# A change to a kernel

A Trainium2 kernel in raw Bass. Each change is traced through the code before it is run; then its result is given, and at the end why.

## The inputs

From the reference program:

~~~python
D_MODEL = 1024
BATCH = 1
SEQ = 256
DEPTH = 1
D_MIX = D_MODEL
D_ATT = D_MIX // 2
ATT_HEAD_DIM = 64
ATT_HEADS = D_ATT // ATT_HEAD_DIM
D_MLSTM = D_MIX - D_ATT
MLSTM_HEADS = 4
MLSTM_HEAD_DIM = D_MLSTM // MLSTM_HEADS
IN_WIDTH = 3 * D_ATT + 4 * D_MLSTM + 2 * MLSTM_HEADS
MOBA_BLOCK = 256
MOBA_TOPK = 3
MOBA_Q_CHUNK = 32
ROPE_THETA = 10000.0
MLSTM_CHUNK = 128
CONV_WIDTH = 4
N_GROUPS = 4
EXPERTS_PER_GROUP = 8
N_EXPERTS = N_GROUPS * EXPERTS_PER_GROUP
TOP_K_EXPERTS = 2
D_EXPERT = 512
MOE_BLOCK_ROWS = 256
NORM_EPS = 1e-6
NEG_INF = -1e30
DEPTH_2 = 2
N_MEM = 256
EPS = 1e-6
SEQ_WIDTH = 2 * D_MODEL
XA_HEADS = 4
XA_HEAD_DIM = D_MODEL // XA_HEADS
XA_WIDTH = XA_HEADS * XA_HEAD_DIM
MIX_WIDTH = SEQ_WIDTH + XA_WIDTH
GLA_HEADS = 4
GLA_DK = (D_MODEL // 2) // GLA_HEADS
GLA_DV = SEQ_WIDTH // GLA_HEADS
GLA_RANK = 16
GLA_TAU = 16.0
GLA_CHUNK = 64
S5_GROUP = 16
S5_GROUPS = SEQ_WIDTH // S5_GROUP
S5_STATE = 64
S5_CHUNK = 128
S5_DT_MIN = 1e-3
S5_DT_MAX = 1e-1
def setup_inputs(seed=0):
    out = dict(first_inputs(seed))
    for name, value in second_inputs(seed + 1).items():
        if name != "x":
            out[name + "_2"] = value
    return out
def setup_inputs(seed=0):
    import zlib
    import numpy as np
    out = dict(_drawn_inputs(seed))
    spreads = {}
    factors = {'norm1_g': 5.428,
     'conv_b': 8.0,
     'attn_out_g': 7.101,
     'mlstm_out_g': 8.0,
     'norm2_g': 3.912,
     'b_rg': 8.0,
     'b_re': 7.808,
     'norm_w_2': 3.109,
     'mem_norm_w_2': 8.0,
     'gla_gate_bias_2': 2.916,
     'gla_out_norm_w_2': 6.811,
     's5_lam_re_2': 200.0,
     's5_b_glu_2': 64.0,
     'final_norm_w_2': 22.489,
     's5_lam_im_2': 25.304,
     's5_log_step_2': 27.68,
     's5_b_re_2': 35.664,
     's5_b_im_2': 35.544,
     's5_c_re_2': 35.08,
     's5_c_im_2': 35.136}
    for name, (base, spread) in spreads.items():
        noise = np.random.default_rng([zlib.crc32(name.encode()), seed]).standard_normal(out[name].shape)
        drawn = base * np.exp(spread * noise) if base else spread * noise
        out[name] = jnp.asarray(drawn.astype(out[name].dtype))
    for name, factor in factors.items():
        out[name] = (out[name] * factor).astype(out[name].dtype)
    return out
~~~

## The kernel

This version passes the check below. Parts that the changes do not touch are left out, as marked.

~~~python
from contextlib import ExitStack
import numpy as np
import concourse.bass as bass
from concourse import mybir
F32 = mybir.dt.float32
F32R = mybir.dt.float32r
BF16 = mybir.dt.bfloat16
I32 = mybir.dt.int32
U32 = mybir.dt.uint32
ALU = mybir.AluOpType
ACT = mybir.ActivationFunctionType
AX = mybir.AxisListType.X
# ... lines 13 to 20 left out
RING = 3
# ... lines 22 to 63 left out
class Core:
    def __init__(self, nc, ctx, dram):
        self.nc, self.ctx, self.dram = nc, ctx, dram
        self.ring = self.sb("ring", [P, RING, TILE])
# ... lines 68 to 76 left out
        self.ps = ctx.enter_context(nc.psum_tensor("ps", [P, 8, 512], F32))
        self.stage_sems = None
        self.landed = [self.sem(f"weights_landed_{j}") for j in range(RING)]
        self.tile_done = self.sem("tile_done")
# ... lines 81 to 108 left out
    def slot(self, n, k=8):
        return self.ring[:, n % RING, :].rearrange("p (k n) -> p k n", k=k)
    def wait_tile(self, pe, n):
        pe.wait_ge(self.landed[n % RING], 16 * (n // RING + 1))
# ... lines 113 to 117 left out
def stream(k, sp, used_from, used_to):
    n0, n1 = used_from + RING, min(used_to + RING, T_END)
    def load(n, j):
        sp.wait_ge(k.tile_done, n - (RING - 1))
        sp.dma_start(k.ring[:, j, :], k.dram["weights"][n]).then_inc(k.landed[j], 16)
    body = (n1 - n0) // RING
    if body > 1:
        with sp.Fori(0, body) as i:
            for j in range(RING):
                sp.wait_ge(k.tile_done, i * RING + (n0 + j - (RING - 1)))
                sp.dma_start(k.ring[:, (n0 + j) % RING, :],
                             k.dram["weights"][bass.ds(i * RING + (n0 + j), 1)].rearrange("a p n -> (a p) n")
                             ).then_inc(k.landed[(n0 + j) % RING], 16)
        n0 += body * RING
    for n in range(n0, n1):
        load(n, n % RING)
# ... lines 134 to 162 left out
class TwoBanks:
# ... lines 164 to 179 left out
    def done(self, p):
        return self.piece_done if self.tile(p) is None else self.k.tile_done
    def full(self, p):
        if self.tile(p) is not None:
            return self.k.tile_done, self.tile(p) + 1
        return self.piece_done, sum(self.tile(q) is None for q, _o in self.pieces[:self.at[p] + 1])
# ... lines 186 to 189 left out
    w, bank = k.slot(n), banks.bank(p)
# ... lines 191 to 205 left out
    w, bank = k.slot(TILE_OF[p]), banks.bank(p)
# ... lines 207 to 225 left out
def stage_mix(k, a):
    nc, d = k.nc, k.dram
    with ExitStack() as ctx:
# ... lines 229 to 245 left out
        t4 = r2[0:4, :].rearrange("p (i t) -> p i t", i=8)
# ... lines 247 to 254 left out
        logf, cum, b, pm, mt, tmp, one = (t4[:, i, :] for i in range(7))
# ... lines 256 to 259 left out
        names = ("small_in", "mix_const_in", "pos_in", "rows_in", "x_in", "mem_in", "w_gate_in", "cexp_ready", "crep_ready",
# ... lines 261 to 263 left out
                 "scored", "masked", "exp_done", "p_turned", "pT_ready", "pv_done", "conv_done", "conv_silu_done",
# ... lines 265 to 267 left out
        (small_in, mix_const_in, pos_in, rows_in, x_in, mem_in, wg_in, cexp_ready, crep_ready, x_summed,
         x_rstd_ready, x_scaled, x_turned, hT_ready, mem_summed, mem_rstd_ready, mem_scaled, mem_turned, memT_ready,
         angles_ready, tables_ready, f_ready, f_exp, q4_zeroed, m_ready, e_ready, quads_ready, rotated, qk_turned, qkT_ready,
         scored, masked, expd, p_turned, pT_ready, pv_done, conv_done, silu_done, a_bc, d_masked, d_exp, s_raw, s_ready,
# ... lines 272 to 281 left out
        with nc.Block() as block:
            @block.sync
            def _(sp):
                def tile(n):
                    if n >= RING:
                        sp.wait_ge(k.tile_done, n - (RING - 1))
                    sp.dma_start(k.ring[:, n % RING, :], d["weights"][n]).then_inc(k.landed[n % RING], 16)
                sp.dma_start(k.cols[:], d["cols"]).then_inc(small_in, 16)
                sp.dma_start(k.const[:], d["consts"]).then_inc(small_in, 16)
                for n in range(RING):
# ... lines 292 to 306 left out
            def _(pe):
# ... lines 308 to 344 left out
                def score(hp):
# ... lines 346 to 352 left out
                    last.then_inc(scored, 1)
# ... lines 354 to 438 left out
                def out_half(i):
                    pe.wait_ge(mixT_ready, i + 1)
                    for n in range(N_OUT):
                        k.wait_tile(pe, TILE_OF[f"O{n}"])
                        w = k.slot(TILE_OF[f"O{n}"])
                        for t in range(TT):
# ... lines 445 to 447 left out
                            if i:
                                last.then_inc(k.tile_done if t else o_part, 1)
# ... lines 450 to 557 left out
            def _(dve):
# ... lines 559 to 613 left out
                dve.tensor_tensor(logf, logf, tmp, ALU.subtract)
# ... lines 615 to 619 left out
                dve.tensor_tensor(b, ig, cum, ALU.subtract)
# ... lines 621 to 630 left out
                dve.tensor_tensor(sc[:, 2:3], total, sc[:, 0:1], ALU.subtract)
# ... lines 632 to 637 left out
                dve.tensor_tensor(one, tmp, mt, ALU.subtract)
                dve.tensor_tensor(a_rows[:], cum, mt, ALU.subtract)
# ... lines 640 to 653 left out
                for t in range(TT):
# ... lines 655 to 662 left out
                    dve.tensor_tensor(dst[:, :, 0, :], dst[:, :, 0, :], swp[:, :, 0, :], ALU.subtract)
# ... lines 664 to 667 left out
                def mask(hp):
                    dve.wait_ge(scored, hp + 1)
# ... lines 670 to 784 left out
                for n in range(N_OUT):
                    for t in range(TT):
                        if t == 0:
                            dve.wait_ge(o_part, n + 1)
                        else:
                            dve.wait_ge(k.tile_done, TILE_OF[f"O{n}"] + 1)
# ... lines 791 to 799 left out
def stage_route(k, a):
    with ExitStack() as ctx:
# ... lines 802 to 821 left out
        with k.nc.Block() as block:
            @block.sync
            def _(sp):
                def tile(n):
                    sp.wait_ge(k.tile_done, n - (RING - 1))
                    sp.dma_start(k.ring[:, n % RING, :], k.dram["weights"][n]).then_inc(k.landed[n % RING], 16)
# ... lines 828 to 832 left out
                for j in range(RING):
# ... lines 834 to 837 left out
                for n in range(T_END_FIRST - RING, T_END_FIRST):
                    sp.wait_ge(k.tile_done, n + 1)
                    load_expert(k, sp, a, 1, n % RING)
# ... lines 841 to 917 left out
            def _(dve):
# ... lines 919 to 935 left out
                for t in range(TT):
                    dve.max_index(gi[:, t, :], gm[:, t, :], g8[:, t, :])
                    dve.tensor_scalar(ge[:, t, :], a["logits"][:, t, 0:4], gm[:, t, 0:1], None, ALU.subtract)
# ... lines 939 to 960 left out
                dve.tensor_tensor(dl[:], et[:, :, 1], et[:, :, 0], ALU.subtract).then_inc(gap_ready, 1)
# ... lines 962 to 970 left out
                dve.tensor_tensor(rest[:], h_tm, a["h2"][:, :, 0, :], ALU.subtract).then_inc(rest_ready, 1)
# ... lines 972 to 990 left out
                dve.tensor_tensor(a["h2"][:, :, 2, :], rest[:], a["h2"][:, :, 1, :], ALU.subtract)
# ... lines 992 to 1005 left out
def stage_experts(k, a):
    S2, HALF = 2 * SLOTS, TILE // 2
    with ExitStack() as ctx:
# ... lines 1009 to 1017 left out
        landed, rings = a["expert_landed"], (a["ring2"], k.ring)
# ... lines 1019 to 1027 left out
        with k.nc.Block() as block:
            @block.sync
            def _(sp):
                n_pass = passes(sp)
                def load(b, step, tile):
                    for j in range(3):
                        sp.wait_ge(done, step * 3 + (j + 1 + DONE0))
                        for h in range(2):
                            at = slice(h * HALF, (h + 1) * HALF)
                            sp.dma_start(rings[b][:, j, at], tile(j)[:, at]).then_inc(landed[b][j][h], 16)
# ... lines 1038 to 1046 left out
                for n in range(T_END_FIRST, T_END_FIRST + RING):
                    sp.wait_ge(done, n_pass * (3 * N_EXP) + (n % RING + 1 - 3 + DONE0))
                    sp.dma_start(k.ring[:, n % RING, :], k.dram["weights"][n]).then_inc(k.landed[n % RING], 16)
            @block.tensor
            def _(pe):
# ... lines 1052 to 1072 left out
                with pe.Fori(0, n_pass) as p:
                    with pe.Fori(0, N_EXP // 2) as i:
                        for b in range(2):
# ... lines 1076 to 1079 left out
                            for j in range(2):
                                for h in range(2):
                                    pe.wait_ge(landed[b][j][h], n_landed)
# ... lines 1083 to 1103 left out
                            for h in range(2):
                                pe.wait_ge(landed[b][2][h], n_landed)
# ... lines 1106 to 1161 left out
def stage_first_end(k, a):
    with ExitStack() as ctx:
# ... lines 1164 to 1171 left out
        with k.nc.Block() as block:
# ... lines 1173 to 1194 left out
            def _(act):
# ... lines 1196 to 1199 left out
                for t in range(TT):
                    act.wait_ge(*((half_done, 1) if t == 0 else (k.tile_done, T_END_FIRST + 1)))
# ... lines 1202 to 1219 left out
            def _(pe):
# ... lines 1221 to 1235 left out
                memory_half(1, range(KD // 2, KD)).then_inc(k.tile_done, 1)
def first_block(k, a):
    with ExitStack() as ctx:
        rows = k.hold_rows(("b_g1", "b_g2"), ctx)
        a |= {
# ... lines 1241 to 1245 left out
            "expert_landed": [[[k.sem(f"expert_landed_{b}_{j}_{h}") for h in range(2)] for j in range(RING)] for b in range(2)],
            "gate_rows_in": rows,
        }
        with ExitStack() as mixing:
            k.mix_const = k.sb("mix_const", [P, N_MIX_CONST], ctx=mixing)
            stage_mix(k, a)
        a["ring2"] = k.sb("ring2", [P, RING, TILE], ctx=ctx)
        a["h2"] = k.sb("h2", [P, TT, 3, D], BF16, ctx=ctx)
        a["norm_f"] = k.sb("norm_f", [P, D], ctx=ctx)
        a |= {"y": k.sb("y", [P, 512], ctx=ctx), "selT": k.sb("selT", [P, 2, TOK], ctx=ctx)}
        stage_route(k, a)
        stage_experts(k, a)
        stage_first_end(k, a)
OUT_ORDER = {"gla": ((0, 0), (0, 1), (0, 2), (1, 2), (1, 0), (1, 1)), "s5": ((0, 2), (0, 0), (0, 1), (1, 2), (1, 0), (1, 1))}
class OutProjection:
    PLACE = {"p1": (0, 0), "p6": (0, 1), "p5": (1, 0), "p7": (1, 1), "p4": (2, 0), "p3": (3, 0), "p2": (3, 1)}
    PRODUCTS = ("p1", "p6", "p5", "p7", "p4", "p3", "p2")
    def __init__(self, k, name, first, zT, bases, row_sums, weight_sums, ctx, sq=None):
        self.k, self.first, self.zT, self.bases, self.order = k, first, zT, bases, OUT_ORDER[name]
        self.row_sums, self.weight_sums = row_sums, weight_sums
        self.rows_ready = [k.sem(f"{name}_out_rows_ready_{kb}") for kb in range(3)]
        self.weights_ready = k.sem(f"{name}_out_weights_ready")
        self.bank_done = k.sem(f"{name}_out_bank_done")
        self.added = k.sem(f"{name}_out_added")
        self.summed = k.sem(f"{name}_out_squared")
        self.sq = k.sb(f"{name}_out_sq", [P, 512], ctx=ctx) if sq is None else sq
        self.part = k.sb(f"{name}_out_part", [P, TOK], ctx=ctx)
        self.ss = k.sb(f"{name}_out_ss", [P, TT, 2], ctx=ctx)
        self.rstd = k.sb(f"{name}_out_rstd", [P, TT], ctx=ctx)
        self.rstd_ready = k.sem(f"{name}_out_rstd_ready")
    def rows_of(self, kb):
        return [self.zT[:, 8 * kb + 4 * j:8 * kb + 4 * j + 4, t * P:(t + 1) * P] for t in range(TT) for j in range(2)]
    def weights_of(self, i):
        w = self.k.slot(self.first + i)
        return [w[:, 4 * j:4 * j + 4, TOK * n:TOK * n + TOK] for j in range(2) for n in range(2)]
    def sum_of(self, n, p):
        b, h = self.PLACE[p]
        return self.k.ps[:, self.bases[n] + b, TOK * h:TOK * h + TOK]
    def ends(self, i):
        n = self.order[i][0]
        return all(m != n for m, _kb in self.order[i + 1:])
    def dve_rows(self, dve, kb):
        a11, a12, a21, a22 = self.rows_of(kb)
        s1, s2, s4 = self.row_sums[kb]
        dve.tensor_tensor(s1, a21, a22, ALU.add)
        dve.drain()
        dve.tensor_tensor(s2, s1, a11, ALU.subtract)
# ... lines 1293 to 1311 stand in the diff
        k.wait_tile(pe, self.first + i)
        pe.wait_ge(self.rows_ready[kb], 1)
        pe.wait_ge(self.weights_ready, i + 1)
        a11, a12, s3, a22 = self.rows_of(kb)
        b11, t3, b21, b22 = self.weights_of(i)
        s1, s2, s4 = self.row_sums[kb]
        t1, t2, t4 = self.weight_sums[i % 2]
        factors = {"p1": (a11, b11), "p2": (a12, b21), "p3": (s4, b22), "p4": (a22, t4), "p5": (s1, t1), "p6": (s2, t2),
                   "p7": (s3, t3)}
        for p in products:
            rows, w = factors[p]
            for kk in range(4):
                last = pe.matmul(self.sum_of(n, p), rows[:, kk, :], w[:, kk, :],
                                 start=(first and kk == 0 and self.PLACE[p][1] == 0), stop=(self.ends(i) and kk == 3),
                                 skip_group_check=True)
            if p == self.PRODUCTS[-1]:
                last.then_inc(k.tile_done, 1)
            elif self.ends(i) and p in ("p6", "p7", "p4"):
                last.then_inc(self.bank_done, 1)
    def dve_add(self, dve, n):
        x11, x12, x21, x22 = (self.k.x[:, t, n * 512 + TOK * h:n * 512 + TOK * h + TOK] for t in range(TT) for h in range(2))
        v, add = self.part[:], lambda x, y: dve.tensor_tensor(x, x, y, ALU.add)
        dve.wait_ge(self.bank_done, 3 * n + 1)
        dve.tensor_copy(v, self.sum_of(n, "p1"))
        dve.drain()
        add(x11, v)
        dve.drain()
        add(v, self.sum_of(n, "p6"))
        dve.drain()
        add(x12, v)
        add(x21, v)
        add(x22, v)
        dve.drain()
        dve.wait_ge(self.bank_done, 3 * n + 2)
        add(x21, self.sum_of(n, "p7"))
        add(x12, self.sum_of(n, "p5"))
        add(x22, self.sum_of(n, "p7"))
        dve.drain()
        add(x22, self.sum_of(n, "p5"))
        dve.wait_ge(self.bank_done, 3 * n + 3)
        add(x21, self.sum_of(n, "p4")).then_inc(self.added, 1)
        dve.wait_ge(self.k.tile_done, self.first + max(i for i in range(6) if self.order[i][0] == n) + 1)
        add(x12, self.sum_of(n, "p3"))
        add(x11, self.sum_of(n, "p2")).then_inc(self.added, 1)
# ... lines 1356 to 1368 left out
def stage_gla_layer(k, a):
    with ExitStack() as ctx:
# ... lines 1371 to 1384 left out
        lr, li, ls, th, red, redc, t1, t2, ar, ai = (sb(f"s5_{x}", [P, 64]) for x in (
            "lam_re", "lam_im", "log_step", "th", "red", "redc", "t1", "t2", "ar", "ai"))
# ... lines 1387 to 1401 left out
        (low_in, half_done, out_dve, out_act, r_done, rT_ready, g_pre, abs_ready, log_ready, g_ready, cum_done, exp_done,
         dec_ready, turned, qkT_ready, att_done, att_ready, upd_done, state_ready, tile_out, o_ready, o_copied, summed,
         rstd_ready, o_normed, o_turned, z_ready, scored, max_ready, xa_exp_done, p_ready, p_turned, pT_ready,
# ... lines 1405 to 1424 left out
        def wait_half(engine, i):
            engine.wait_ge(k.tile_done if i % 2 else half_done, T_GLA + i // 2 + 1 if i % 2 else i // 2 + 1)
# ... lines 1427 to 1430 left out
        with k.nc.Block() as block:
# ... lines 1432 to 1441 left out
            def _(pe):
                def half(i):
# ... lines 1444 to 1459 left out
                    last.then_inc(k.tile_done if h else half_done, 1)
# ... lines 1461 to 1507 left out
                    for t in range(TT):
                        last = pe.transpose(endT_ps[:, h, t, :], key[0:64, t, h * P:(h + 1) * P], k.c("ident")[0:64, 0:64])
                last.then_inc(turned, 1)
                half(8)
                pe.wait_ge(qkT_ready, 1)
                for h in range(4):
                    for t in range(TT):
                        s = slice(t * P, (t + 1) * P)
                        last = pe.matmul(k.ps[:, 4 + h // 2, 256 * (h % 2) + t * P:256 * (h % 2) + (t + 1) * P],
                                         kT[:, h, s], qT[:, h, s], start=True, stop=True)
                for h in range(4):
                    for t in range(TT):
                        last = pe.matmul(cross_ps[:, 2 * h + t, :], endT[:, h, t, :], qT[:, h, t * P + 64:(t + 1) * P],
                                         start=True, stop=True)
                last.then_inc(att_done, 1)
                for i in range(9, 12):
                    half(i)
                pe.wait_ge(att_ready, 1)
                pe.wait_ge(out_act, 12 - DVE_HALVES)
                for h in range(4):
                    update(0, h)
                half(12)
                pe.wait_ge(state_ready, 4)
                intra(0).then_inc(o_ready, 1)
                half(13)
                pe.wait_ge(tile_out, 1)
                intra(1)
                inter(1).then_inc(o_ready, 1)
                half(14)
                for i in range(15, 22):
                    half(i)
                for r in range(2):
                    pe.wait_ge(o_normed, 1)
                    if r:
                        pe.wait_ge(z_ready, 1)
                    turn(k, pe, v[:, :, r * 1024:(r + 1) * 1024], KD, fm(lo), o_turned)
                    half(22 + r)
                for i in range(24, HALVES):
                    half(i)
                pe.wait_ge(out_act, HALVES - DVE_HALVES)
                for h in range(4):
                    for t in range(TT):
                        for c in range(2):
                            last = pe.matmul(s_ps[:, 2 * h + t, :], xqT[:, 2 * h + c, t * P:(t + 1) * P],
                                             kmT[:, 2 * h + c, :], start=(c == 0), stop=(c == 1))
                last.then_inc(scored, 1)
                out.pe_tile(pe, 0)
                pe.wait_ge(p_ready, 1)
                for h in range(4):
                    for m in range(2):
                        for t in range(TT):
                            last = pe.transpose(t_ps[:, h, m, t * P:(t + 1) * P], p[:, 2 * h + t, m * P:(m + 1) * P],
                                                k.c("ident"))
                last.then_inc(p_turned, 1)
                out.pe_tile(pe, 1, out.PRODUCTS[:4])
                pe.wait_ge(pT_ready, 1)
                for f in range(8):
                    for m in range(2):
                        last = pe.matmul(fm(hi)[:, f, :], vm[:, m, f * P:(f + 1) * P], pT[:, f // 2, m, :],
                                         start=(m == 0), stop=(m == 1))
                last.then_inc(xa_out, 1)
                out.pe_tile(pe, 1, out.PRODUCTS[4:])
                out.pe_tile(pe, 2)
                pe.wait_ge(z_ready, 3)
                out.pe_tile(pe, 3)
                out.pe_tile(pe, 4)
                pe.wait_ge(ab_ready, 1)
                pe.wait_ge(out.added, 2)
                pe.transpose(k.ps[:, 0, 0:P], ab[:].rearrange("p c n -> p (c n)"), k.c("ident")).then_inc(ab_turned, 1)
                out.pe_tile(pe, 5)
                pe.wait_ge(ab_copied, 1)
                for j, t in enumerate((1, 0)):
                    pe.wait_ge(s5_scaled, j + 1)
                    for f in range(KD):
                        last = pe.transpose(hT_ps[:, t, f // 4, f % 4], xn[:, t, f * P:(f + 1) * P], k.c("ident"))
                        if f % 4 == 3:
                            last.then_inc(s5_turned, 1)
            @block.scalar
            def _(act):
                def take(i):
                    wait_half(act, i)
                    act.activation(half_dst(i), half_bank(i), ACT.Silu if i in Z_HALVES else ACT.Copy).then_inc(out_act, 1)
                act.wait_ge(abs_ready, 1)
                act.activation(lg, lg, ACT.Exp, scale=-1.0)
                act.drain()
                act.activation(lg, lg, ACT.Ln, bias=1.0).then_inc(log_ready, 1)
                take(4)
                act.wait_ge(cum_done, 1)
                act.activation(eq[:], two(2), ACT.Exp)
                act.activation(ek[:], two(2), ACT.Exp, scale=-1.0)
                act.activation(lg, two(4), ACT.Exp)
                act.activation(decay[:], k.ps[:, 0, 0:16], ACT.Exp).then_inc(exp_done, 1)
                for i in range(5, 16):
                    take(i)
                act.wait_ge(o_copied, 1)
                for t in range(TT):
                    for h in range(4):
                        i = 4 * t + h
                        act.activation(junk[:], v[:, t, h * 512:(h + 1) * 512], ACT.Square,
                                       accum_out=ss[:, i:i + 1]).then_inc(summed, 1)
                        act.drain()
                for i in range(16, HALVES):
                    take(i)
                act.wait_ge(max_ready, 1)
                for i in range(8):
                    last = act.activation(p[:, i, :], s_ps[:, i, :], ACT.Exp, bias=mx[:, i:i + 1], scale=1.0 / 16.0,
                                          accum_out=rs[:, i:i + 1])
                last.then_inc(xa_exp_done, 1)
                act.wait_ge(lam_in, 48)
                act.activation(ls[:], ls[:], ACT.Exp).then_inc(dt_ready, 1)
                act.wait_ge(args_ready, 1)
                act.activation(a["decay"][:], a["decay"][:], ACT.Exp)
                act.activation(ai[:], red[:], ACT.Sin)
                act.activation(ar[:], redc[:], ACT.Sin).then_inc(trig_ready, 1)
                out.act_squares(act, 0)
                act.wait_ge(ab_turned, 1)
                act.activation(ab_T[:], k.ps[:, 0, 0:P], ACT.Copy).then_inc(ab_copied, 1)
                act.wait_ge(ab_copied, 1)
                act.dma_start(k.dram["s5_ab_rows"].rearrange("c n p -> (c n) p"), ab_T[:]).then_inc(ab_out, 16)
                out.act_squares(act, 1)
            @block.gpsimd
# ... lines 1629 to 1634 stand in the diff
                def take(i):
                    wait_half(dve, i)
                    dve.tensor_copy(half_dst(i), half_bank(i)).then_inc(out_dve, 1)
                dve.memset(a["half_pi"][:], float(np.pi / 2))
                take(0)
                dve.wait_ge(r_done, 1)
                dve.tensor_copy(rT[:], k.ps[0:16, 2, 0:TOK]).then_inc(rT_ready, 1)
                take(1)
                dve.wait_ge(g_pre, 1)
                dve.tensor_tensor(g, two(0), bc(k.row("gla_bias"), 1, TT), ALU.add)
                dve.drain()
                dve.scalar_tensor_tensor(out=lg, in0=g, scalar=-1.0, in1=g, op0=ALU.mult, op1=ALU.max).then_inc(abs_ready, 1)
                take(2)
                dve.wait_ge(log_ready, 1)
                dve.scalar_tensor_tensor(out=g, in0=g, scalar=0.0, in1=lg, op0=ALU.min, op1=ALU.subtract)
                dve.drain()
                dve.tensor_scalar(g, g, 1.0 / 16.0, None, ALU.mult).then_inc(g_ready, 1)
                take(3)
                dve.drain()
                dve.wait_ge(exp_done, 1)
                dve.scalar_tensor_tensor(out=q, in0=q, scalar=128 ** -0.5, in1=eq[:], op0=ALU.mult, op1=ALU.mult)
                dve.tensor_tensor(ek[:], key, ek[:], ALU.mult)
                dve.drain()
                dve.tensor_tensor(key, key, lg, ALU.mult).then_inc(dec_ready, 1)
                dve.memset(att, 0.0)
                dve.wait_ge(turned, 9)
                dve.tensor_copy(qT[:], fm(two(0)))
                dve.tensor_copy(endT[:], endT_ps)
                dve.tensor_copy(kT[:], fm(two(2))).then_inc(qkT_ready, 1)
                dve.drain()
                dve.wait_ge(att_done, 1)
                dve.copy_predicated(att, bc(k.c("chunk_tri"), 1, 8).bitcast(U32),
                                    k.ps[:, 4:6, :].rearrange("p b (i t) -> p (b i) t", i=4))
                for h in range(4):
                    dve.tensor_scalar(qT[:, h, 192:256], qT[:, h, 192:256], decay[:, 2 * (4 + h):2 * (4 + h) + 1], None, ALU.mult)
                dve.drain()
                dve.tensor_copy(att[0:64, :, 64:128], cross_ps).then_inc(att_ready, 1)
                for h in range(5):
                    if h < 4:
                        dve.wait_ge(upd_done, h + 1)
                        dve.tensor_scalar(state[:, h, :], state_ps(h)[:, 0, :], decay[:, 2 * h + 1:2 * h + 2], None, ALU.mult)
                    if h:
                        dve.tensor_tensor(state[:, h - 1, :], state[:, h - 1, :], state_ps(h - 1)[:, 1, :], ALU.add
                                          ).then_inc(state_ready, 1)
                    dve.drain()
                dve.wait_ge(o_ready, 1)
                dve.tensor_copy(v[:, 0, :].rearrange("p (h e) -> p h e", h=4), lo).then_inc(tile_out, 1)
                dve.wait_ge(o_ready, 2)
                dve.tensor_copy(v[:, 1, :].rearrange("p (h e) -> p h e", h=4), lo).then_inc(o_copied, 1)
                dve.wait_ge(rstd_ready, 1)
                for t in range(TT):
                    for h in range(4):
                        o = v[:, t, h * 512:(h + 1) * 512]
                        i = 4 * t + h
                        last = dve.scalar_tensor_tensor(out=o, in0=o, scalar=rstd[:, i:i + 1], in1=k.row("gla_out_g"),
                                                        op0=ALU.mult, op1=ALU.mult)
                last.then_inc(o_normed, 1)
                for r in range(2):
                    dve.wait_ge(o_turned, KD * (r + 1))
                    dve.wait_ge(out_act, 16 + 4 * r - DVE_HALVES)
                    z = zT[:, 8 * r:8 * r + 8, :]
# ... lines 1696 to 1703 stand in the diff
                dve.tensor_scalar(mx[:], mx[:], -1.0 / 16.0, None, ALU.mult).then_inc(max_ready, 1)
                dve.wait_ge(xa_exp_done, 1)
                dve.reciprocal(rs[:], rs[:])
                dve.drain()
                for i in range(8):
                    last = dve.tensor_scalar(p[:, i, :], p[:, i, :], rs[:, i:i + 1], None, ALU.mult)
# ... lines 1710 to 1722 stand in the diff
                dve.drain()
                range_reduce(dve, red[:], t1[:], th[:])
                dve.drain()
                dve.tensor_scalar(a["turns"][:], red[:], 1.0 / TWO_PI, None, ALU.mult)
                quarter_turn(dve, redc[:], t1[:], red[:]).then_inc(args_ready, 1)
                dve.wait_ge(trig_ready, 1)
                dve.tensor_tensor(ab[:, 0, :], ar[:], a["decay"][:], ALU.mult)
                dve.tensor_tensor(ab[:, 1, :], ai[:], a["decay"][:], ALU.mult)
                dve.tensor_tensor(t1[:], lr[:], lr[:], ALU.mult)
                dve.tensor_tensor(t2[:], li[:], li[:], ALU.mult)
                dve.drain()
                dve.sem_inc(ab_ready, 1)
                dve.tensor_tensor(a["decay"][:], a["decay"][:], a["decay"][:], ALU.mult)
                dve.tensor_scalar(ar[:], ab[:, 0, :], -1.0, None, ALU.add)
                dve.tensor_tensor(t1[:], t1[:], t2[:], ALU.add)
                dve.drain()
                dve.reciprocal(t1[:], t1[:])
                dve.tensor_tensor(th[:], ar[:], lr[:], ALU.mult)
                dve.tensor_tensor(red[:], ab[:, 1, :], li[:], ALU.mult)
                dve.tensor_tensor(redc[:], ab[:, 1, :], lr[:], ALU.mult)
                dve.tensor_tensor(t2[:], ar[:], li[:], ALU.mult)
                dve.drain()
                dve.tensor_tensor(th[:], th[:], red[:], ALU.add)
                dve.tensor_tensor(redc[:], redc[:], t2[:], ALU.subtract)
                dve.drain()
                pairs = lambda x: x.rearrange("p (q j) -> p q j", j=4)
                coef_re, coef_im = a["coef"][:, 0], a["coef"][:, 1]
                dve.tensor_tensor(coef_re[:, :, 0, :], pairs(th[:]), pairs(t1[:]), ALU.mult)
                dve.tensor_tensor(coef_im[:, :, 0, :], pairs(redc[:]), pairs(t1[:]), ALU.mult)
                dve.drain()
                dve.tensor_tensor(pairs(th[:]), coef_re[:, :, 0, :], pairs(ab[:, 0, :]), ALU.mult)
                dve.tensor_tensor(pairs(t2[:]), coef_im[:, :, 0, :], pairs(ab[:, 1, :]), ALU.mult)
                dve.tensor_tensor(pairs(red[:]), coef_re[:, :, 0, :], pairs(ab[:, 1, :]), ALU.mult)
                dve.tensor_tensor(pairs(redc[:]), coef_im[:, :, 0, :], pairs(ab[:, 0, :]), ALU.mult)
                dve.drain()
                dve.tensor_tensor(coef_re[:, :, 1, :], pairs(th[:]), pairs(t2[:]), ALU.subtract)
                dve.tensor_tensor(coef_im[:, :, 1, :], pairs(red[:]), pairs(redc[:]), ALU.add)
# ... lines 1760 to 1767 stand in the diff
                    dve.tensor_scalar(xn[:, t, :], k.x[:, t, :], out.rstd[:, t:t + 1], None, ALU.mult).then_inc(s5_scaled, 1)
                gain = k.col("norm_w_2", 8, KD)
                for j, t in enumerate((1, 0)):
                    for b in range(2):
                        dve.wait_ge(s5_turned, 2 * j + b + 1)
                        dve.tensor_tensor(k.hT[:, 4 * b:4 * b + 4, t * P:(t + 1) * P], hT_ps[:, t, b],
                                          bc(gain[:, 4 * b:4 * b + 4], 2, P), ALU.mult)
def stage_s5_scan(k, a):
    with ExitStack() as ctx:
        sb = lambda name, s: k.sb(name, s, ctx=ctx)
        S = TOK // 2
        b_fm, b_sm, a_fm = sb("b_raw", [P, 2, 2, P]), sb("b_by_state", [P, 2, 2, P]), sb("s5_a_rows", [P, 2, 2, P])
        ab, t_ab = sb("ab_bar", [P, 2, P]), sb("ab_tmp", [P, 2, 2, P])
        craw, cb, ct = sb("c_raw", [P, 2, 4, 2, 32]), sb("c_bar", [P, 2, 2, 2, 4, 32]), sb("c_tmp", [P, 2, 2, 4, 32])
        skip, own = sb("skip", [P, P]), sb("pair_diag", [P, P])
        sin, cos = ([sb(f"s5_{x}{i}", [P, 4, S]) for i in range(2)] for x in ("sin", "cos"))
        z_re, z_im, t_re, t_im = (sb(f"s5_{x}", [P, 4, S]) for x in ("z_re", "z_im", "t_re", "t_im"))
        x_re, x_im = (sb(f"s5_{x}", [P, 4, S + 1]) for x in ("x_re", "x_im"))
        b_in, c_in, bs_in = ([k.sem(f"s5_{x}_in_{i}") for i in range(2)] for x in ("b", "c", "b_by_state"))
        names = ("own_in", "c_bar_ready", "ab_bar_ready", "bu_done", "bu_used", "n_ready", "frac_ready", "turn_ready",
                 "table_used", "rotated", "skip_done", "skip_ready", "y_done", "y_out", "first_half_done", "half_out")
        (own_in, cb_ready, ab_ready, bu_done, bu_used, n_ready, frac_ready, turn_ready, table_used, rotated, skip_done,
         skip_ready, y_done, y_out, half_done, half_out) = (k.sem(f"s5_{x}") for x in names)
        N = 16
        even = k.c("iota256").rearrange("p (c e) -> p e c", e=2)[:, 0, :]
        u_of = lambda q: a["uT"][:, q, :].rearrange("p (c e) -> p e c", e=2)
        vr, vi = (k.ps[:, 0:4, c * S:(c + 1) * S] for c in range(2))
        dsts = [a["uT"][:, 4 * m:4 * m + 4, :] for m in range(4)] + [a["zT"][:, 4 * m:4 * m + 4, :] for m in range(6)]
        dsts += [a["xqT"][:, 4 * m:4 * m + 4, :] for m in range(2)] + [a["kmT"][:, 4 * m:4 * m + 4, :] for m in range(2)]
        dsts += [a["vm"][:, :, m * 512:(m + 1) * 512] for m in range(2)]
        n_half = 2 * len(dsts)
        halves_of = [[2 * q + 2, 2 * q + 3] for q in range(14)] + [[30], [31]]
        def half_bank(i):
            bank = k.ps[:, 6 + i % 2, :]
            return bank if i >= 28 else bank.rearrange("p (f t) -> p f t", f=2)
        with k.nc.Block() as block:
            @block.sync
            def _(sp):
                def load_b(q):
                    sp.dma_start(b_fm[:, q % 2], k.dram["s5_b"][q]).then_inc(b_in[q % 2], 16)
                    for j in range(4):
                        sp.dma_start(a_fm[32 * j:32 * j + 32, q % 2], k.dram["s5_ab_rows"][:, 4 * q + j, :]
                                     .partition_broadcast(32)).then_inc(b_in[q % 2], 16)
# ... lines 1811 to 1814 left out
                def load_tile(m):
                    sp.wait_ge(k.tile_done, T_S5 + m - (RING - 1))
                    sp.dma_start(k.ring[:, (T_S5 + m) % RING, :], k.dram["weights"][T_S5 + m]
                                 ).then_inc(k.landed[(T_S5 + m) % RING], 16)
# ... lines 1819 to 1825 left out
                load_tile(RING)
                for q in range(N):
# ... lines 1828 to 1834 left out
                    for i in halves_of[q]:
                        if i % 2:
                            load_tile(i // 2 + RING)
# ... lines 1838 to 1854 left out
            def _(pe):
                def half(i):
# ... lines 1857 to 1872 left out
                    last.then_inc(k.tile_done if h else half_done, 1)
# ... lines 1874 to 1920 left out
            def _(act):
# ... lines 1922 to 1938 left out
                def take(i):
                    act.wait_ge(k.tile_done if i % 2 else half_done, T_S5 + i // 2 + 1 if i % 2 else i // 2 + 1)
# ... lines 1941 to 1957 left out
            def _(dve):
                def fraction(q):
                    b = q % 2
                    dve.wait_ge(n_ready, q + 1)
                    for j in range(4):
                        last = dve.scalar_tensor_tensor(out=sin[b][:, j, :], in0=even,
                                                        scalar=a["turns"][:, 4 * q + j:4 * q + j + 1], in1=sin[b][:, j, :],
                                                        op0=ALU.mult, op1=ALU.subtract)
                    last.then_inc(frac_ready, 1)
                def step_in(q):
# ... lines 1968 to 1972 left out
                    dve.tensor_tensor(ab[:, 0, :], t_ab[:, 0, 0, :], t_ab[:, 1, 1, :], ALU.subtract)
# ... lines 1974 to 1985 left out
                for q in range(N):
# ... lines 1987 to 1999 left out
                    dve.tensor_tensor(z_im[:], z_im[:], t_im[:], ALU.subtract)
# ... lines 2001 to 2014 left out
                    dve.tensor_tensor(e_re, e_re, t_re[:], ALU.subtract)
# ... lines 2016 to 2020 left out
def stage_s5_out(k, a, out_dram):
    with ExitStack() as ctx:
# ... lines 2023 to 2026 left out
        names = ("xa1_scored", "xa1_max_ready", "xa1_exp_done", "xa1_p_ready", "xa1_turned", "xa1_pT_ready", "xa1_out_done",
                 "y_gelu", "z_silu", "sig_ready", "z_ready", "xa1_z_ready", "sig_used", "stored", "normed")
        (scored, max_ready, exp_done, p_ready, turned, pT_ready, out_done, y_gelu, z_silu, sig_ready, z_ready,
# ... lines 2030 to 2041 left out
        with k.nc.Block() as block:
# ... lines 2043 to 2052 left out
            def _(pe):
                def glu(n):
# ... lines 2055 to 2057 left out
                    for r in range(2):
# ... lines 2059 to 2068 left out
                        last.then_inc(k.tile_done, 1)
# ... lines 2070 to 2074 left out
                last.then_inc(scored, 1)
# ... lines 2076 to 2098 left out
            def _(act):
# ... lines 2100 to 2104 left out
                    last = act.activation(p[:, i, :], s_ps[:, i, :], ACT.Exp, bias=mx[:, i:i + 1], scale=1.0 / 16.0,
                                          accum_out=rs[:, i:i + 1])
                last.then_inc(exp_done, 1)
                act.activation(zT[:], zT[:], ACT.Silu).then_inc(z_silu, 1)
                for n in range(4):
                    act.wait_ge(k.tile_done, T_GLU + 2 * n + 2)
                    if n >= 2:
                        act.wait_ge(sig_used, n - 1)
                    for f in range(4):
                        last = act.activation(sig[:, n % 2, f, :], gate_ps(n)[:, f, :], ACT.Sigmoid,
                                              bias=k.col("s5_b_glu", 4 * n + f))
                    last.then_inc(sig_ready, 1)
                for n in range(2):
                    out.act_squares(act, n)
            @block.vector
            def _(dve):
                dve.wait_ge(scored, 1)
                dve.tensor_reduce(mx[:], s_ps[:], AX, ALU.max)
                dve.drain()
                dve.tensor_scalar(mx[:], mx[:], -1.0 / 16.0, None, ALU.mult).then_inc(max_ready, 1)
                dve.wait_ge(exp_done, 1)
                dve.reciprocal(rs[:], rs[:])
                dve.drain()
                for i in range(8):
                    last = dve.tensor_scalar(p[:, i, :], p[:, i, :], rs[:, i:i + 1], None, ALU.mult)
                last.then_inc(p_ready, 1)
                dve.wait_ge(y_gelu, 2)
                dve.wait_ge(z_silu, 1)
                dve.tensor_tensor(zT[:, 0:16, :], zT[:, 0:16, :], uT[:], ALU.mult)
                dve.wait_ge(turned, 1)
                dve.tensor_copy(pT[:], t_ps[:]).then_inc(pT_ready, 1)
                dve.drain()
                def gate(n):
                    z = zT[:, 4 * n:4 * n + 4, :]
                    dve.wait_ge(sig_ready, n + 1)
                    dve.tensor_tensor(z, z, sig[:, n % 2], ALU.mult).then_inc(z_ready, 1)
                    dve.drain()
                    dve.sem_inc(sig_used, 1)
                gate(0)
                gate(1)
                dve.wait_ge(out_done, 1)
                z = zT[:, 16:24, :]
                dve.tensor_tensor(z, z, o_ps[:], ALU.mult).then_inc(xa_z_ready, 1)
# ... lines 2148 to 2163 stand in the diff
                    dve.wait_ge(out.rstd_ready, j + 1)
                    dve.scalar_tensor_tensor(out=k.x[:, t, :], in0=k.x[:, t, :], scalar=out.rstd[:, t:t + 1],
# ... lines 2166 to 2171 stand in the diff
        a = {"zT": k.sb("zT", [P, 24, TOK], ctx=ctx), **mem}
        for n in ("decay", "turns"):
            a[n] = k.sb(f"s5_{n}", [P, 64], ctx=ctx)
        a["coef"] = k.sb("s5_coef", [P, 4, 16, 2, 4], ctx=ctx)
        a["half_pi"] = k.sb("half_pi", [P, 1], ctx=ctx)
        stage_gla_layer(k, a)
        k.clear_stage_sems()
        a |= {"uT": k.sb("uT", [P, 16, TOK], ctx=ctx), "xqT": k.sb("s5_xqT", [P, 8, TOK], ctx=ctx)}
        stage_s5_scan(k, a)
        stage_s5_out(k, a, out)
def build(nc, dram, out):
    with ExitStack() as ctx:
        k = Core(nc, ctx, dram)
        mem = {"kmT": k.sb("kmT", [P, 8, TOK]), "vm": k.sb("vm", [P, TT, 1024])}
        first_block(k, dict(mem))
        k.clear_stage_sems()
        tail(k, mem, out)
def constants():
    c = {"consts": np.zeros((P, N_CONST), np.float32), "mix_consts": np.zeros((P, N_MIX_CONST), np.float32)}
    p = np.arange(P)
    def put(name, value):
        group, table = ("consts", CONSTS) if name in CONSTS else ("mix_consts", MIX_CONSTS)
        a, b = table[name]
        c[group][:, a:b] = np.asarray(value, np.float32).reshape(P, -1)
    put("ident", np.eye(P))
    q = p[:, None, None] + P * np.arange(TT)[None, :, None]
    put("causal", np.where(np.arange(TOK)[None, None, :] <= q, 0.0, NEG))
    put("causal_t", np.where(p[:, None] <= p[None, :], 0.0, NEG))
    put("inv_freq", np.tile(np.float32(10000.0) ** (-np.arange(32, dtype=np.float32) / np.float32(32)), (P, 1)))
    put("iota64", np.tile(np.arange(2 * SLOTS) % SLOTS, (P, 1)))
    hot = np.zeros((P, 4, P))
    for h in range(4):
        hot[h, h] = 1.0
    put("one_hot4", hot)
    same = p[:, None] // 64 == p[None, :] // 64
    put("chunk_tri", same & (p[:, None] <= p[None, :]))
    put("chunk_suffix", same & (p[:, None] > p[None, :]))
    put("chunk_ind", p[:, None] // 64 == np.arange(2)[None, :])
    put("iota256", np.tile(np.arange(TOK), (P, 1)))
    put("minus_half", np.full((P, 16), -0.5))
    put("before", p[:, None] < p[None, :])
    put("ones", np.ones((P, P)))
    put("quarters", np.tile(p[:, None] % 32 == 0, (1, P)))
# ... lines 2215 to 2304 left out
~~~

## The check

Each version is built for the chip and then run in the instruction-level simulator with its race detector on. The run must end, and the outputs must be finite and agree with the reference within bounds. A version can fail by a data race, a semaphore race, a deadlock, NaN or inf, wrong values, a read of memory that it has not written, or a refusal by the build. The simulator fills memory that was never written with NaN and refuses most reads of bytes that still belong to an earlier tile.

## Change 1, to the kernel above

~~~diff
--- before.py
+++ after.py
@@ -1293,19 +1293,19 @@
         dve.drain()
         dve.tensor_tensor(s4, a12, s2, ALU.subtract)
         dve.tensor_tensor(a21, a11, a21, ALU.subtract).then_inc(self.rows_ready[kb], 1)
-    def dve_weights(self, dve, i):
+    def pool_weights(self, pool, i):
         n = self.first + i
         b11, b12, b21, b22 = self.weights_of(i)
         t1, t2, t4 = self.weight_sums[i % 2]
-        dve.wait_ge(self.k.landed[n % RING], 16 * (n // RING + 1))
+        pool.wait_ge(self.k.landed[n % RING], 16 * (n // RING + 1))
         if i >= 2:
-            dve.wait_ge(self.k.tile_done, n - 1)
-        dve.tensor_tensor(t1, b12, b11, ALU.subtract)
-        dve.drain()
-        dve.tensor_tensor(t2, b22, t1, ALU.subtract)
-        dve.tensor_tensor(b12, b22, b12, ALU.subtract)
-        dve.drain()
-        dve.tensor_tensor(t4, b21, t2, ALU.subtract).then_inc(self.weights_ready, 1)
+            pool.wait_ge(self.k.tile_done, n - 1)
+        pool.tensor_tensor(t1, b12, b11, ALU.subtract)
+        pool.drain()
+        pool.tensor_tensor(t2, b22, t1, ALU.subtract)
+        pool.tensor_tensor(b12, b22, b12, ALU.subtract)
+        pool.drain()
+        pool.tensor_tensor(t4, b21, t2, ALU.subtract).then_inc(self.weights_ready, 1)
     def pe_tile(self, pe, i, products=PRODUCTS):
         k, (n, kb) = self.k, self.order[i]
         first = all(m != n for m, _kb in self.order[:i])
@@ -1629,6 +1629,8 @@
             def _(pool):
                 pool.wait_ge(summed, 8)
                 rsqrt_mean(k, pool, rstd[:], ss[:], 512).then_inc(rstd_ready, 1)
+                for i in range(6):
+                    out.pool_weights(pool, i)
                 out.pool_rstd(pool)
             @block.vector
             def _(dve):
@@ -1696,8 +1698,6 @@
                     dve.tensor_tensor(z, z, fm(lo), ALU.mult).then_inc(z_ready, 1)
                     dve.drain()
                     out.dve_rows(dve, r)
-                for i in range(2):
-                    out.dve_weights(dve, i)
                 dve.wait_ge(scored, 1)
                 dve.tensor_reduce(mx[:], s_ps[:], AX, ALU.max)
                 dve.drain()
@@ -1710,13 +1710,11 @@
                 last.then_inc(p_ready, 1)
                 dve.wait_ge(p_turned, 1)
                 dve.tensor_copy(pT, t_ps).then_inc(pT_ready, 1)
-                out.dve_weights(dve, 2)
                 dve.wait_ge(xa_out, 1)
                 z = zT[:, 16:24, :]
                 dve.tensor_tensor(z, z, fm(hi), ALU.mult).then_inc(z_ready, 1)
                 dve.drain()
                 out.dve_rows(dve, 2)
-                out.dve_weights(dve, 3)
                 dve.wait_ge(dt_ready, 1)
                 dve.tensor_tensor(a["decay"][:], lr[:], ls[:], ALU.mult)
                 dve.tensor_tensor(th[:], li[:], ls[:], ALU.mult)
@@ -1760,8 +1758,6 @@
                 dve.drain()
                 dve.tensor_scalar(a["coef"][:, 2:4], a["coef"][:, 0:2], -1.0, None, ALU.mult)
                 out.dve_add(dve, 0)
-                out.dve_weights(dve, 4)
-                out.dve_weights(dve, 5)
                 out.dve_add(dve, 1)
                 for j, t in enumerate((1, 0)):
                     dve.wait_ge(out.rstd_ready, j + 1)
@@ -2148,16 +2144,10 @@
                 dve.drain()
                 out.dve_rows(dve, 2)
                 gate(2)
-                out.dve_weights(dve, 0)
                 out.dve_rows(dve, 0)
                 gate(3)
-                out.dve_weights(dve, 1)
                 out.dve_rows(dve, 1)
-                out.dve_weights(dve, 2)
-                out.dve_weights(dve, 3)
                 out.dve_add(dve, 0)
-                out.dve_weights(dve, 4)
-                out.dve_weights(dve, 5)
                 dve.wait_ge(rows_in, 16)
                 out.dve_add(dve, 1)
                 for j, t in enumerate((1, 0)):
@@ -2166,6 +2156,9 @@
                                              in1=k.row("final_norm"), op0=ALU.mult, op1=ALU.mult).then_inc(normed, 1)
             @block.gpsimd
             def _(pool):
+                pool.wait_ge(scored, 1)
+                for i in range(6):
+                    out.pool_weights(pool, i)
                 out.pool_rstd(pool)
 def tail(k, mem, out):
     with ExitStack() as ctx:
~~~

### Trace

1. The diff, hunk by hunk.
 - `dve_weights` becomes `pool_weights`: same waits on `landed[n % RING]` and `tile_done`, same four subtractions on the ring slot and `weight_sums[i % 2]`, same `weights_ready` increment, now on the GPSIMD queue.
 - GLA stage, gpsimd: six `pool_weights` calls between `rsqrt_mean` and `pool_rstd`.
 - GLA stage, vector: calls 0 and 1 (before `scored`), 2 (after `pT_ready`), 3 (after `dve_rows(dve, 2)`), and 4 and 5 (between the two `dve_add`) go away.
 - S5 output stage, vector: all six calls go.
 - S5 output stage, gpsimd: `pool.wait_ge(scored, 1)`, then six calls, then `pool_rstd`.

2. Legality. `weights_of` returns views `w[:, 4 * j:4 * j + 4, TOK * n:TOK * n + TOK]` of the SBUF ring, shape [128, 4, 256]. `t1`, `t2` and `t4` enter `pe.matmul` through `factors` as moving operands. TensorE reads SBUF only, so they are in SBUF too. The Trainium skill's GPSIMD page says that engine cannot touch PSUM but runs an elementwise `TENSOR_TENSOR`. No operand here is in PSUM, so on that count the engine is legal.

3. Order inside one call. Does GPSIMD see its own results? `t1` is written, then `pool.drain()`, then `t2` reads `t1` and `b12` is overwritten, then a drain, then `t4` reads `t2`. The write of `b12` follows a drain after `t1` has read the old `b12`. The reads of `b22` by `t2` and by the `b12` update do not conflict. The GPSIMD page warns about partitions written by a different core; each operand here covers the same 128 partitions, so each core reads its own, and drains separate the steps anyway. The final increment is on `t4`, behind the drain that follows `b12`. PE waiting for `weights_ready >= i + 1` therefore gets `t3` and all three sums.

4. The ring and the sums buffers over trips, with first = F.
 - i=0: waits for tile F to land, writes sums[0] and slot F % 3.
 - i=1: tile F+1, sums[1].
 - i=2: `tile_done >= F+1`, which is the completion of tile F; sums[0] is free.
 - i=3: `tile_done >= F+2`, tile F+1 complete; sums[1] is free.
 - i=5: `tile_done >= F+4`, tile F+3 complete; sums[1] is free.
 Slot reuse: tile F+3 is loaded after `tile_done >= F+1`. PE increments that after `weights_ready >= 1`, hence after GPSIMD's accesses of that slot. The cross-engine write-after-read pairs close.

5. Counting. Is any `weights_ready` increment produced twice or by two engines? Every call in both stages leaves the vector queue, six appear on GPSIMD, and the queue increments 1 to 6 in order. The semaphore name is separate for each `OutProjection`. One producer remains, and `i + 1` is met only by it.

6. Deadlock in GLA. GPSIMD waits `summed >= 8`, increments `rstd_ready`, then blocks on tile F. DVE needs only `rstd_ready` to reach `o_normed`; PE proceeds through `turn` and the later halves, and tiles land. Call 2 waits for PE's tile 0, which needs `rows_ready[0]` from `dve_rows(dve, 0)` and the first weights, both available. Call 5 needs tiles up to F+3 complete; tile F+3 uses rows kb=2, from `dve_rows(dve, 2)`, after `xa_out`. PE tile 5 follows `ab_turned`, which requires `ab_ready` and `added >= 2`. DVE gives both without asking for any `pool_rstd` result, since its wait on `out.rstd_ready` is after `dve_add(1)`. No cycle appears.

7. Earlier users of the GLA sums memory. GPSIMD no longer inherits DVE's program order. Could it write while an old user still reads? Tile F lands only after `tile_done >= F-2`. The halves from 22 are issued behind `o_normed`, and half(23) also behind both turns. If the projection has its 28 halves in 14 tiles, which the printed shapes suggest, tile F-3 is halves 22 and 23, so GPSIMD is behind DVE's work up to `o_normed` and PE's reads of `v`. TensorE matmuls complete in program order by its skill page. What DVE does between there and its former call 0 is on `zT`, PSUM and the row sums. The sums' own allocation is left out; the printed chain covers the attention temporaries.

8. Waits lost by DVE in GLA. Call 2's wait for tile F complete preceded `dve_rows(dve, 2)`; `xa_out` comes from PE after `pe_tile(pe, 0)`, so it still holds. Call 3's wait for tile F+1 preceded the `decay`, `th`, `red` computations, which write their own small tensors. Calls 4 and 5 preceded `dve_add(1)`, which itself waits for `bank_done` 4, 5, 6 and for tile 5. The PSUM reads keep their guards.

9. S5 output stage, DVE. Removed call 0 sat after `gate(2)`, which already waits for the sigmoid of glu tile pair 2. Removed call 1 sat after `gate(3)`, behind all eight glu tiles. `dve_rows(0)` and `dve_rows(1)` keep these gates, and the adds keep `bank_done` and `tile_done`.

10. S5 output stage, GPSIMD. Here the start moves earlier. Tile F+1 lands after `tile_done >= F-1`; with eight glu tiles just before F, the last glu tile may still run, and `gate(3)` may still read `sig`. If `weight_sums[1]` shared bytes with `uT` or `sig`, this would race. The row and weight sums allocations are in omitted lines, so no such sharing is shown. The explicit `scored` wait covers reuse of the score operands `xqT` and `kmT`. Softmax and `pT` users are not shown to share either.

11. S5 deadlock. `scored` needs PE and earlier inputs, not weights. PE reaches tile F after glu, and the calls then follow step 4. `pool_rstd` remains last, with consumers only after the second add.

12. Weighing. No printed line gives a certain failure: operands are legal, each producer is unique, and both sums buffers and ring slots are handed over through `weights_ready`, `tile_done` and `landed`. The riskiest new access is the early GPSIMD write to `weight_sums[1]` in the last stage, ordered by tile F+1's `landed` wait and by `scored`; only an unseen alias with `uT` or `sig` would defeat it. The forecast is a pass, with a data race as the remaining danger.

Verdict before the run: it passes the check (chance of passing: 77 in 100).

### Result

The version failed with a data race.

~~~text
PsumBankConflict: PSUM bank conflict (core 0): PE WRITE(ps) and the earlier DVE READ(ps) both use PSUM bank 0, partitions 0-31, and nothing orders them: the earlier instruction is DVE instruction #510 and engine PE is only synchronized with DVE instructions through #509.
Prior Instruction I-3382 : DVE TensorTensor wait:S[half_out_act]>=16 out=[dt.float32@zT_set+2048:[[6144, 128], [1, 2048]]] in=[dt.float32@zT_set+2048:[[6144, 128], [1, 2048]], dt.float32@ps_set:[[4096, 128], [1, 2048]]] op=AluOpType.mult  update:S[gla_z_ready]++1
Current Instruction I-2885 :  PE Matmult wait:S[gla_out_weights_ready]>=1 out=[dt.float32@ps_set:[[4096, 128], [1, 256]]] in=[dt.float32@ring_set:[[12288, 128], [1, 256]], dt.float32@zT_set:[[6144, 128], [1, 128]]] start_tensor_calc=True stop_tensor_calc=False tile_size=(128, 128) tile_position=(0, 0) 
~~~

## Trying a fix

PE's write of PSUM bank 0 has no order after DVE #510. The DVE line (offset 2048, `half_out_act` >= 16, update `gla_z_ready`) is `dve.tensor_tensor(z, z, fm(lo), ALU.mult)` at r=1, reading `fm(lo)`. The PE line is p1 of `out.pe_tile(pe, 0)`. Its `rows_ready[0]` comes from `dve_rows(dve, 0)`, before #510. Only `weights_ready` >= 1 covered #510, because call 0 followed the r loop; moving it to GPSIMD cut that. A repair can put #510 before the first `weights_ready`. A GPSIMD wait for `z_ready` 2 does so and also guards the sums memory. The last stage may have the same slip: calls 0 and 1 stood behind `gate(2)` and `gate(3)`, while `rows_ready[2]` precedes `gate(2)`; `gate_ps` likely shares the projection's banks.

~~~diff
--- before.py
+++ after.py
@@ -1630,4 +1630,5 @@
                 pool.wait_ge(summed, 8)
                 rsqrt_mean(k, pool, rstd[:], ss[:], 512).then_inc(rstd_ready, 1)
+                pool.wait_ge(z_ready, 2)
                 for i in range(6):
                     out.pool_weights(pool, i)
@@ -2159,4 +2160,5 @@
                 pool.wait_ge(scored, 1)
                 for i in range(6):
+                    pool.wait_ge(z_ready, min(i + 3, 4))
                     out.pool_weights(pool, i)
                 out.pool_rstd(pool)
~~~

The chain #510, `z_ready` 2, GPSIMD, `weights_ready` 1, PE now orders bank 0. In the last stage `z_ready` 3 and 4 restore the places of calls 0 and 1. Both counts come from DVE work that preceded those calls before, so no new cycle appears, and later increments follow the counted ones on DVE. Calls 2 to 5 lose order that `rows_ready`, `z_ready` 3 and `added` supply again. Unseen sharing of memory is the remaining risk. Chance of passing: 86 in 100.

The patched version passed the check.

The run confirms the wait for `z_ready` 2 in the GLA stage; the patched version was not run on a chip. It cures the race by real order but adds more than needed: the sums of calls 0 and 1 no longer overlap the second multiply. "The same slip" in the last stage is a guess at left-out bank lines; no run tested that hunk alone, and it holds sums behind the gates. That the wait for `z_ready` 2 also guards the sums memory is not shown either, since the allocation of the sums is left out. A PE wait before `out.pe_tile(pe, 0)` is another place.

## Why change 1 failed

The PSUM page of the Trainium skill gives the rule: TensorE and VectorE accesses to one bank × quadrant must be ordered. Before the change, DVE raised `weights_ready` in `dve_weights(0)`, after both trips and their `dve.drain()`, so PE's wait covered every PSUM read before it.

On a chip an overlap raises `PSUM_COLLISION` with wrong reads, and an early matmul overwrites turned data. Whether timing produces it is not run.

The trace in hindsight. Step 7 went wrong. It states "What DVE does between there and its former call 0 is on `zT`, PSUM and the row sums", then asks only who uses the sums memory. The PSUM read was named and dropped. Step 8 listed waits lost by DVE, not the DVE order that PE lost when `weights_ready` changed producer. Step 5 took one producer as sufficient.

The printed code pointed to the overlap, though the lines that set `lo`, `hi` and the projection's `bases` are left out. `fm(hi)` is written between pieces of `pe_tile(pe, 1, ...)` while column half 0 is still accumulating, so that half uses the other four banks, those of `fm(lo)`. The transpose into `k.ps[:, 0, 0:P]` waits for `out.added >= 2`, which puts bank 0 in that half.

Step 12 forecast a pass although the printed lines pointed to this overlap. Handing over the sums buffers and ring slots says nothing about the PSUM banks that PE writes after `weights_ready`. It also ranked an early write to `weight_sums[1]` in the last stage as the riskiest access. That possible alias is not the reported fault, and the patched version delays that write, so its pass does not settle it.

To carry over. When a semaphore's producer moves to another engine, list everything the old producer had finished before its increment, and check each waiter's next reads and writes, PSUM banks included, against that list. Waits kept inside the moved function show only what the new producer needs.
